# A change to a kernel

A Trainium2 kernel in raw Bass. Each change is traced through the code before it is run; then its result is given, and at the end why.

## The inputs

From the reference program:

~~~python
D_MODEL = 1024
BATCH = 1
SEQ = 512
DEPTH = 1
PLE_DIM = 256
SGU_WIDTH = D_MODEL
SGU_CHUNK = 128
SGU_GROUPS = 8
SGU_GROUP_WIDTH = SGU_WIDTH // SGU_GROUPS
V_DIM = 128
MLA_HEADS = D_MODEL // V_DIM
QK_NOPE = 128
QK_ROPE = 64
QK_DIM = QK_NOPE + QK_ROPE
Q_LORA = 384
KV_LORA = 256
ROPE_THETA = 10000.0
Q_BLOCK = 128
N_EXPERTS = 64
N_GROUPS = 8
EXPERTS_PER_GROUP = N_EXPERTS // N_GROUPS
TOPK_GROUPS = 4
TOP_K = 8
EXPERT_FF = 256
SHARED_FF = 256
ROUTED_SCALE = 2.5
NORM_EPS = 1e-6
LN_EPS = 1e-5
NEG_INF = -1e30
kernel_name = 'hybrid_sgu_mla_moe_block'
_drawn_inputs = setup_inputs
def setup_inputs(seed: int = 0) -> dict:
    key = jax.random.key(seed)
    ks = iter(jax.random.split(key, 48))
    f32 = jnp.float32
    L = DEPTH
    def nrm(shape, fan_in):
        return jax.random.normal(next(ks), shape, f32) * (fan_in ** -0.5)
    def gain(shape):
        return 1.0 + 0.05 * jax.random.normal(next(ks), shape, f32)
    def small(shape, s):
        return s * jax.random.normal(next(ks), shape, f32)
    in_width = sum(_in_sizes())
    x = jax.random.normal(next(ks), (BATCH, SEQ, D_MODEL), f32)
    p = jax.random.normal(next(ks), (L, BATCH, SEQ, PLE_DIM), f32)
    offsets = jax.random.randint(next(ks), (BATCH, 1), 0, 4096, dtype=jnp.int32)
    positions = offsets + jnp.arange(SEQ, dtype=jnp.int32)[None, :]
    return {
        'x': x,
        'p': p,
        'positions': positions,
        'g_mix': gain((L, D_MODEL)),
        'w_in': nrm((L, D_MODEL, in_width), D_MODEL),
        'sgu_ln_g': gain((L, SGU_WIDTH)),
        'sgu_ln_b': small((L, SGU_WIDTH), 0.02),
        'sgu_w': nrm((L, SGU_GROUPS, SGU_CHUNK, SGU_CHUNK), SGU_CHUNK),
        'sgu_b': small((L, SGU_GROUPS, SGU_CHUNK), 0.02),
        'mla_g_qa': gain((L, Q_LORA)),
        'mla_w_qb': nrm((L, Q_LORA, MLA_HEADS * QK_DIM), Q_LORA),
        'mla_g_kva': gain((L, KV_LORA)),
        'mla_w_kvb': nrm((L, KV_LORA, MLA_HEADS * (QK_NOPE + V_DIM)), KV_LORA),
        'qk_g_q_nope': gain((L, QK_NOPE)),
        'qk_g_k_nope': gain((L, QK_NOPE)),
        'qk_g_q_rope': gain((L, QK_ROPE)),
        'qk_g_k_rope': gain((L, QK_ROPE)),
        'w_o': nrm((L, D_MODEL, D_MODEL), D_MODEL),
        'g_ffn': gain((L, D_MODEL)),
        'w_router': nrm((L, D_MODEL, N_EXPERTS), D_MODEL),
        'b_router': small((L, N_EXPERTS), 0.01),
        'w_exp_gate': nrm((L, N_EXPERTS, D_MODEL, EXPERT_FF), D_MODEL),
        'w_exp_up': nrm((L, N_EXPERTS, D_MODEL, EXPERT_FF), D_MODEL),
        'w_exp_down': nrm((L, N_EXPERTS, EXPERT_FF, D_MODEL), EXPERT_FF),
        'w_sh_gate': nrm((L, D_MODEL, SHARED_FF), D_MODEL),
        'w_sh_up': nrm((L, D_MODEL, SHARED_FF), D_MODEL),
        'w_sh_down': nrm((L, SHARED_FF, D_MODEL), SHARED_FF),
        'g_ple_in': gain((L, D_MODEL)),
        'w_ple_gate': nrm((L, D_MODEL, D_MODEL), D_MODEL),
        'w_ple_proj': nrm((L, PLE_DIM, D_MODEL), PLE_DIM),
        'g_ple_out': gain((L, D_MODEL)),
    }
def setup_inputs(seed=0):
    import zlib
    import numpy as np
    out = dict(_drawn_inputs(seed))
    spreads = {}
    factors = {'qk_g_q_rope': 2.764, 'g_ple_in': 8.0, 'g_ple_out': 2.88}
    for name, (base, spread) in spreads.items():
        noise = np.random.default_rng([zlib.crc32(name.encode()), seed]).standard_normal(out[name].shape)
        drawn = base * np.exp(spread * noise) if base else spread * noise
        out[name] = jnp.asarray(drawn.astype(out[name].dtype))
    for name, factor in factors.items():
        out[name] = (out[name] * factor).astype(out[name].dtype)
    return out
~~~

## The kernel

This version passes the check below. Parts that the changes do not touch are left out, as marked.

~~~python
import concourse.bass as bass
from concourse import mybir
from contextlib import ExitStack
import numpy as np
def hybrid_block_kernel(nc, a, out):
    F32, F32R, BF16 = mybir.dt.float32, mybir.dt.float32r, mybir.dt.bfloat16
    I32, U32 = mybir.dt.int32, mybir.dt.uint32
    ALU, ACT, AX = mybir.AluOpType, mybir.ActivationFunctionType, mybir.AxisListType
    P = 128
    SEQ, D = a["x"].shape[1], a["x"].shape[2]
    NT, KD = SEQ // P, D // P
    PLE = a["p"].shape[3]
    G = a["sgu_w"].shape[1]
    QL, KVL = a["mla_w_qb"].shape[1], a["mla_w_kvb"].shape[1]
# ... lines 15 to 17 left out
    E = a["w_router"].shape[2]
    FF = a["w_exp_gate"].shape[3]
# ... lines 20 to 22 left out
    EPS, LN_EPS, THETA = 1e-6, 1e-5, 10000.0
    BIG = 1e30
    LAT = QL + KVL + ROPE
    KQ, KKV, KF = QL // P, KVL // P, FF // P
    OFF_U, OFF_V, OFF_LAT, OFF_GA, OFF_GB = 0, D, 2 * D, 2 * D + LAT, 3 * D + LAT
    NA = H * NT
    RING = 4
    WGU, WDN = KD * 2 * FF, KF * D
    WEXP = WGU + WDN
    NS = P
    NPASS_MAX = -(-SEQ // NS)
    Q_LOOP = (E - 8) // RING
    DE = D + E
# ... lines 36 to 42 stand in the diff
        def sb(name, width, dt=F32):
# ... lines 44 to 49 left out
        def sem(name):
            return ctx.enter_context(nc.semaphore(name))
        bank = [ctx.enter_context(nc.psum_tensor(f"bank{i}", [P, 512], F32)) for i in range(8)]
        def v2(t, at, x, y):
            return t[:, at:at + x * y].rearrange("p (x y) -> p x y", x=x)
        def v3(t, at, x, y, z):
            return t[:, at:at + x * y * z].rearrange("p (x y z) -> p x y z", x=x, y=y)
        xr_ = sb("resid", NT * D)
# ... lines 58 to 62 left out
        (win0, win0_r), (win1, win1_r) = sb2("win0", 4096), sb2("win1", 4096)
        win, win_r = (win0, win1), (win0_r, win1_r)
        ya_ = sb("ya", 2 * DE + 2 * D)
        ya = v2(ya_, 0, NT, D)
        xg = [ya_[:, i * DE:(i + 1) * DE] for i in range(2)]
        yo = [ya_[:, 2 * DE + i * D:2 * DE + (i + 1) * D] for i in range(2)]
        arena, arena_r = sb2("arena", RING * WEXP)
# ... lines 70 to 101 left out
        probs = [arena[:, o_qc + i * SEQ:o_qc + (i + 1) * SEQ] for i in range(2)]
        probsT = [arena[:, o_qc + (2 + i) * SEQ:o_qc + (3 + i) * SEQ] for i in range(2)]
        otmp = [arena[:, o_otmp + i * P:o_otmp + (i + 1) * P] for i in range(2)]
        lng, lnb = arena[:, o_sq:o_sq + D], arena[:, o_sq + D:o_sq + 2 * D]
# ... lines 106 to 130 stand in the diff
        work, work_r = sb2("work", 3328)
        wo_at = [(arena_r, 3 * WEXP + i * 512) for i in range(WEXP // 512)] + [(work_r, D + i * 512) for i in range(4)]
        wo_hi = [[t_[:, o:o + 512] for t_, o in wo_at[c * KD:(c + 1) * KD]] for c in range(2)]
        x_hi = v2(work_r, D, KD, P)
        sg = work[:, 2 * D:2 * D + FF]
        a_ = [work[:, 2 * D + FF * (1 + i):2 * D + FF * (2 + i)] for i in range(2)]
# ... lines 137 to 149 stand in the diff
        invf = sb("inv_freq", HR)[:, :]
# ... lines 151 to 156 left out
        sm = sb("small", 208)
# ... lines 158 to 174 left out
        st = [sm[:, 44 + 4 * i:48 + 4 * i] for i in range(8)]
        ssl, msl = sm[:, 76:88], sm[:, 88:100]
# ... lines 177 to 183 left out
        rt_sc = v2(work, D, NT, E)
# ... lines 185 to 199 left out
        ld_late = sem("late_loaded")
        ld_p, ld_pj, wo_hi_r, wo_lo_r, mT_hi = sem("p_loaded"), sem("proj_loaded"), sem("wo_hi_ready"), sem("wo_lo_ready"), sem("mT_hi_ready")
        win_ready = [sem(f"win_ready{i}") for i in range(2)]
# ... lines 203 to 205 left out
        tr_done, tr_free = sem("tr_done"), [sem(f"tr_free{i}") for i in range(2)]
        pj_done, pj_free = sem("pj_done"), [sem(f"pj_free{i}") for i in range(4)]
# ... lines 208 to 216 left out
        s_done, nm_ready, exp_done = sem("s_done"), sem("nm_ready"), sem("exp_done")
# ... lines 218 to 230 stand in the diff
        gidx_set, sidx_set, wt_ready = sem("gather_tokens_set"), sem("scatter_tokens_set"), sem("weight_ready")
# ... lines 232 to 236 left out
        dn_hi, dn_lo = sem("down_hi_ready"), sem("down_lo_ready")
# ... lines 238 to 244 stand in the diff
        T_H, T_WSP, T_LAT, T_KPE, T_Q = 0, 2 * NT, 2 * NT + 2, 2 * NT + 2 + KQ + KKV, 2 * NT + 3 + KQ + KKV
# ... lines 246 to 253 stand in the diff
        def chunk_width(w):
# ... lines 255 to 260 left out
        def last_P(w):
# ... lines 262 to 267 left out
            return P_PLE
# ... lines 269 to 275 stand in the diff
            val = b * int(E * per_expert) + c if b is not None else c
# ... lines 277 to 280 left out
        def bc(row, n):
            return row.rearrange("(o n) -> o n", o=1).broadcast_to([P, n])
        block = ctx.enter_context(nc.Block())
        @block.sync
        def _(sp):
            for t in range(NT):
                sp.dma_start(x[:, t, :], a["x"][0, t * P:(t + 1) * P, :]).then_inc(ld_x[t], 16)
            def free(w):
                sp.wait_ge(pj_done, last_P(w))
            def chunk(w, dst, src):
                if w >= 2:
                    free(w - 2)
                sp.dma_start(dst, src).then_inc(win_ready[w % 2], 16)
# ... lines 294 to 325 left out
            for c in range(2):
                w = W_WO + c
                chunk(w, v2(win[w % 2], 0, KD, 512),
                      a["w_o"][0][:, c * 512:(c + 1) * 512].rearrange("(k p) n -> p k n", p=P))
# ... lines 330 to 372 stand in the diff
                    expert_gu(q * RING + r, r, one=False)
                    sp.wait_ge(dn_done, q * RING + (r - RING + 1))
                    expert_dn(q * RING + r, r, one=False)
# ... lines 376 to 386 left out
            for c in range(2):
                sp.dma_start(g_raw[c], a["w_ple_gate"][0][:, c * 512:(c + 1) * 512].rearrange(
                    "(k p) n -> p k n", p=P)).then_inc(win_ready[c], 16)
# ... lines 390 to 401 stand in the diff
                    sp.wait_ge(g_x, 2 * t + i + 1)
# ... lines 403 to 405 left out
        def _(pool):
            steps = [0]
            def link(ins):
                steps[0] += 1
                ins.then_inc(pool_step, 1)
                pool.wait_ge(pool_step, steps[0])
# ... lines 412 to 468 left out
            for n in range(NA):
# ... lines 470 to 474 left out
                if n == 0:
                    pool.wait_ge(tr_done, T_K)
                if k == 0 and not low_part:
                    pool.wait_ge(win_ready[c], win_count(W_WO + c))
# ... lines 479 to 481 left out
                else:
                    pool.wait_ge(wo_hi_r, n // 2 + 1)
                    pool.tensor_tensor(v2(win_r[c % 2], 0, KD, 512)[:, k, :], w_, wo_hi[c][k].bitcast(F32),
# ... lines 485 to 494 stand in the diff
            last_token = pool.to_reg(SEQ - 1)
            def tokens(q, j):
                return idx[:, j:j + 1] if q is None else idx[:, bass.ds(q * RING + j, 1)]
            def gather_rows(q, j, count):
                pool.sem_inc(held, 1)
                pool.tensor_copy(gidx[j % 4][:, :], tokens(q, j)).then_inc(gidx_set, 1)
                pool.wait_ge(gidx_set, count)
                pool.sem_inc(held, 1)
# ... lines 503 to 561 left out
        def _(act):
# ... lines 563 to 588 left out
            def evac(w, t):
                act.wait_ge(pj_done, 4 * w + t + 1)
                b_ = bank[t]
                half = slice((w % 2) * 512, (w % 2 + 1) * 512)
                if w == 0:
                    act.activation(lat[:, t, 0:QL], b_[:, 0:QL], ACT.Copy)
                    act.activation(trash(t * QL, QL), b_[:, 0:QL], ACT.Square,
                                   accum_out=ssl[:, t:t + 1]).then_inc(pj_free[t], 1)
                elif w == 1:
                    act.activation(lat[:, t, QL:LAT], b_[:, 0:KVL + ROPE], ACT.Copy)
                    act.activation(trash(NT * QL + t * KVL, KVL), b_[:, 0:KVL], ACT.Square,
                                   accum_out=ssl[:, NT + t:NT + t + 1])
# ... lines 601 to 641 left out
            for s in range(9):
                if s < 8:
                    for t in range(NT):
# ... lines 645 to 656 left out
                        b_ = bank[n % 4]
# ... lines 658 to 679 left out
            for s in range(NA + 1):
                if s < NA:
# ... lines 682 to 686 left out
                    act.activation(probs[s % 2][:, 0:W], bank[s % 2][:, 0:W], ACT.Exp, bias=nm[:, s % 4:s % 4 + 1],
                                   accum_out=rs[:, s % 4:s % 4 + 1]).then_inc(exp_done, 1)
# ... lines 689 to 701 left out
            def x_rms(t):
                for half in range(2):
                    n = P_WO + 2 * t + half
                    act.wait_ge(pj_free[n % 4], n // 4 + 1)
                act.activation(h2s[t], x[:, t, :], ACT.Square, accum_out=st[0][:, t:t + 1]).then_inc(rms_sq, 1)
                act.wait_ge(rms_ms, NT + t + 1)
                act.activation(st[2][:, t:t + 1], st[1][:, t:t + 1], ACT.Sqrt).then_inc(rms_rt, 1)
            def h2T_evac(t):
                act.wait_ge(tr_done, T_h2(t) + 1)
                act.dma_start(h2_dram[t * P:(t + 1) * P, 0:D], h2s[t]).then_inc(h2_st, 16)
                act.activation(hT[:, 0:4, t * P:(t + 1) * P], bank[4][:, :].rearrange("p (k q) -> p k q", k=4),
                               ACT.Copy).then_inc(tr_free[0], 1)
            def ple_evac(n):
# ... lines 715 to 722 stand in the diff
                if t + 2 < NT:
                    mT_evac(t + 2)
# ... lines 725 to 743 stand in the diff
                    act.wait_ge(sh_a, m)
                act.activation(sg, bank[m][:, 0:FF], ACT.Silu).then_inc(sh_silu, 1)
            def sh_aT_evac(m):
                act.wait_ge(sh_at, m + 1)
                act.activation(aT[m], bank[4][:, 0:FF].rearrange("p (k q) -> p k q", k=KF),
                               ACT.Copy).then_inc(sh_aT, 1)
            def sh_out(m, b0):
                act.wait_ge(sh_dn, m + 1)
# ... lines 752 to 759 stand in the diff
            sh_gate(3)
# ... lines 761 to 763 left out
            act.wait_ge(sum_st, 16 * NT)
# ... lines 765 to 771 stand in the diff
                if not free or 1 <= j <= E:
# ... lines 773 to 776 left out
                    act.activation(aT_hi[n % 2], bank[4][:, 0:FF].rearrange("p (k q) -> p k q", k=KF),
                                   ACT.Copy).then_inc(at_hi, 1)
# ... lines 779 to 786 stand in the diff
                        cols = slice(2 * FF * i, 2 * FF * (i + 1))
                        act.activation(gu_hi[n % 2][:, :, cols], gu_w[n % RING][:, :, cols], ACT.Copy).then_inc(gu_hi_r, 1)
                if not free or 0 <= j < E:
# ... lines 790 to 792 left out
                    act.activation(wdn_hi[j % 2][:, 0, :], wdn[j % RING][:, 0, :], ACT.Copy).then_inc(dn_hi, 1)
# ... lines 794 to 796 left out
                    act.activation(sg, bank[2 + j % 2][:, 0:FF], ACT.Silu).then_inc(silu_done, 1)
# ... lines 798 to 804 left out
                if not free or 1 <= j <= E:
# ... lines 806 to 814 left out
                    act.activation(yo[n % 2][:, 0:512], bank[6][:, :], ACT.Copy).then_inc(y_out, 1)
                    act.activation(yo[n % 2][:, 512:1024], bank[7][:, :], ACT.Copy).then_inc(y_out, 1)
            with act.Fori(0, n_pass) as b:
                for j in range(-1, 5):
                    step(b, None, j)
                with act.Fori(0, Q_LOOP) as q:
                    for j in range(5, 5 + RING):
# ... lines 822 to 830 stand in the diff
                for half in range(2):
                    T = T_H3 + 2 * t + half
                    act.wait_ge(tr_done, T + 1)
                    if t >= 2:
                        act.wait_ge(g_done, 2 * (t - 1))
                    act.activation(h3T[0][t % 2][:, 4 * half:4 * half + 4, :],
                                   bank[4 + T % 2][:, :].rearrange("p (k q) -> p k q", k=4), ACT.Copy).then_inc(h3_hi, 1)
            def gate(t):
                for half in range(2):
                    act.wait_ge(g_done, 2 * t + half + 1)
                    if t >= 1:
# ... lines 842 to 850 stand in the diff
            act.wait_ge(f_ms, 1)
            act.activation(st[2], st[1], ACT.Sqrt).then_inc(f_rt, 1)
# ... lines 853 to 859 left out
        def _(dve):
            steps = [0]
            def link(ins):
                steps[0] += 1
                ins.then_inc(dve_step, 1)
                dve.wait_ge(dve_step, steps[0])
            def mean(dst, src, n, eps):
                return dve.tensor_scalar(dst, src, 1.0 / n, eps, ALU.mult, ALU.add)
# ... lines 868 to 1024 left out
            def mT_low(t):
                for half in range(2):
                    T = T_M + 2 * t + half
                    dve.wait_ge(mT_hi, 2 * t + half + 1)
                    ks = slice(4 * half, 4 * half + 4)
                    dve.tensor_tensor(mT[1][t % 2][:, ks, :], half_T(T), mT[0][t % 2][:, ks, :].bitcast(F32),
                                      ALU.subtract).then_inc(tr_free[T % 2], 1)
            def h2T_evac(t):
                dve.wait_ge(tr_done, T_h2(t) + 2)
                dve.tensor_copy(hT[:, 4:8, t * P:(t + 1) * P], half_T(1)).then_inc(tr_free[1], 1)
            mT_low(0)
            mT_low(1)
            for t in range(NT):
                for c in range(2):
                    n = P_WO + 2 * t + c
                    dve.wait_ge(pj_done, n + 1)
                    dst = x[:, t, c * 512:(c + 1) * 512]
                    dve.tensor_tensor(dst, dst, bank[n % 4][:, :], ALU.add).then_inc(pj_free[n % 4], 1)
                if t + 2 < NT:
                    mT_low(t + 2)
                if t >= 1:
                    h2T_evac(t - 1)
                dve.wait_ge(rms_sq, NT + t + 1)
                mean(st[1][:, t:t + 1], st[0][:, t:t + 1], D, EPS).then_inc(rms_ms, 1)
                dve.wait_ge(rms_rt, NT + t + 1)
                link(dve.reciprocal(st[3][:, t:t + 1], st[2][:, t:t + 1]))
                if t == 0:
# ... lines 1052 to 1058 stand in the diff
                    dve.wait_ge(sh_at, m - 1)
                hidden(m, None).then_inc(sh_a, 1)
            def hidden(j, w):
                up = bank[2 + j % 2][:, FF:2 * FF]
                if w is None:
# ... lines 1064 to 1069 stand in the diff
            dve.wait_ge(const_pool, 3)
            dve.wait_ge(rt_score, 1)
            link(dve.tensor_tensor(rt_sel, rt_sc, rep(brt[:, :], [P, NT, E], 1), ALU.add))
# ... lines 1073 to 1096 left out
            dve.tensor_tensor(rt_K, rt_M, rep(kcol, [P, NT, E], 2), ALU.mult).then_inc(K_ready, 1)
            link(dve.tensor_tensor(rt_sc, rt_sc, rt_M, ALU.mult))
            link(dve.tensor_reduce(rden, rt_sc, AX.X, ALU.add))
# ... lines 1100 to 1109 stand in the diff
                    for c in range(2):
# ... lines 1111 to 1115 left out
                        if b is not None:
                            dve.sem_inc(held_dve, 1)
# ... lines 1118 to 1122 left out
            def slot_tokens():
                dve.tensor_scalar(idx[:, :], slot_keys, -1.0, 4096.0, ALU.mult, ALU.add).then_inc(tab_ready, 1)
# ... lines 1125 to 1127 left out
            link(dve.tensor_reduce(cmp_[:, 0:1], counts, AX.X, ALU.max))
            lists_of()
            for i in range(1, NPASS_MAX):
                last = dve.tensor_scalar(cmp_[:, i:i + 1], cmp_[:, 0:1], float(HS * i), None, ALU.is_gt)
# ... lines 1132 to 1143 stand in the diff
            sh_hidden(3)
            def sh_out(m, b0):
                dve.wait_ge(sh_dn, m + 1)
# ... lines 1147 to 1195 left out
            with dve.Fori(0, n_pass) as b:
# ... lines 1197 to 1203 left out
                dve.wait_ge(lists_T, at(b, None, 1 / E, 2))
# ... lines 1205 to 1211 stand in the diff
                    link(dve.tensor_tensor(gt[:, sl], gt[:, sl], pnb[:, t, sl], ALU.mult))
                    dve.tensor_tensor(x[:, t, sl], x[:, t, sl], gt[:, sl], ALU.add).then_inc(g_x, 1)
            def gate_low(c, ks):
                for k in ks:
# ... lines 1216 to 1222 stand in the diff
                    dve.wait_ge(h3_hi, 2 * t + half + 1)
                    ks = slice(4 * half, 4 * half + 4)
                    dve.tensor_tensor(h3T[1][t % 2][:, ks, :], half_T(T), h3T[0][t % 2][:, ks, :].bitcast(F32),
# ... lines 1226 to 1238 stand in the diff
            dve.reciprocal(st[3], st[2]).then_inc(f_inv, 1)
            h3_low(1)
# ... lines 1241 to 1245 left out
        def _(pe):
            def transposes(T, srcs, rows=P):
                if T >= 2:
                    pe.wait_ge(tr_free[T % 2], T // 2)
                for i, src in enumerate(srcs):
                    last = pe.transpose(bank[4 + T % 2][0:rows, i * P:(i + 1) * P], src, ident[:, :])
                last.then_inc(tr_done, 1)
            def project(n, pairs, width):
                if n >= 4:
                    pe.wait_ge(pj_free[n % 4], n // 4)
                for i, (l, r) in enumerate(pairs):
                    last = pe.matmul(bank[n % 4][:, 0:width], l, r, start=(i == 0), stop=(i == len(pairs) - 1))
                return last
            def blocks(z, half):
                return [z[:, k * P:(k + 1) * P] for k in range(4 * half, 4 * half + 4)]
            def tok(t):
                return slice(t * P, (t + 1) * P)
# ... lines 1263 to 1270 left out
            def z_chunk(slot, width, free, before):
                lo = v2(win_r[slot % 2], 0, KD, width)
                for t in range(NT):
# ... lines 1274 to 1278 left out
                    for k in range(KD):
# ... lines 1280 to 1284 left out
                        b_ = bank[t][:, 0:width]
# ... lines 1286 to 1338 left out
            for s in range(NA + 2):
                if s < NA:
# ... lines 1341 to 1344 left out
                    b_ = bank[s % 2]
# ... lines 1346 to 1372 left out
            def h2_T(t):
                pe.wait_ge(h2_n, t + 1)
                for half in range(2):
                    transposes(T_h2(t) + half, blocks(h2s[t], half))
            def logits(t):
                for i in range(2):
                    pe.wait_ge(tr_free[i], T_h2(t) // 2 + 1)
                for k in range(KD):
                    last = pe.matmul(bank[7][:, t * E:(t + 1) * E], hT[:, k, tok(t)], wr[:, k * E:(k + 1) * E],
                                     start=(k == 0), stop=(k == KD - 1))
                return last
# ... lines 1384 to 1387 left out
            for t in range(NT):
                for i in range(2):
                    pe.wait_ge(tr_free[i], T_M // 2 + t + 1)
                for c in range(2):
# ... lines 1392 to 1397 left out
                    project(P_WO + 2 * t + c, pairs, 512).then_inc(pj_done, 1)
                if t + 2 < NT:
# ... lines 1400 to 1425 stand in the diff
                return last
            def hidden_T(a_buf):
                for k in range(KF):
                    last = pe.transpose(bank[4][:, k * P:(k + 1) * P], a_buf.rearrange("q (p k) -> q k p", k=KF)[:, k, :],
                                        ident[:, :])
                return last
            def down(b0, aT_buf, w):
                for half in range(2):
                    for k in range(KF):
                        last = pe.matmul(bank[b0 + half][:, :], aT_buf[:, k, :], w[:, k, half * 512:(half + 1) * 512],
                                         start=(k == 0), stop=(k == KF - 1))
                return last
            def slots_T(b):
# ... lines 1439 to 1445 stand in the diff
                if m >= 1:
                    pe.wait_ge(sh_aT, m)
                hidden_T(a_[m % 2]).then_inc(sh_at, 1)
            def sh_down(m, b0):
# ... lines 1450 to 1457 stand in the diff
            for c in range(2):
# ... lines 1459 to 1473 stand in the diff
            sh_down(2, 2)
# ... lines 1475 to 1479 left out
            def step(b, q, j):
# ... lines 1481 to 1487 left out
                if not free or 0 <= j < E:
# ... lines 1489 to 1493 left out
                    b_ = bank[2 + j % 2][:, :]
# ... lines 1495 to 1516 left out
                if not free or 1 <= j <= E:
# ... lines 1518 to 1524 left out
                    for half in range(2):
                        cols = slice(half * 512, (half + 1) * 512)
                        for k in range(KF):
                            hi, lo = aT_hi[n % 2][:, k, :], aT_lo[n % 2][:, k, :]
                            w_hi = wdn_hi[n % 2][:, k, cols]
                            b_ = bank[6 + half][:, :]
# ... lines 1531 to 1534 left out
            with pe.Fori(0, n_pass) as b:
# ... lines 1536 to 1540 left out
                for j in range(E - 3, E + 1):
# ... lines 1542 to 1547 stand in the diff
                    transposes(T_H3 + 2 * t + half, blocks(x[:, t, :], half))
            h3_T(0)
            for t in range(NT):
                for i in range(2):
                    pe.wait_ge(tr_free[i], T_H3 // 2 + t + 1)
                for half in range(2):
# ... lines 1554 to 1559 stand in the diff
                            pe.wait_ge(g_lo_r, KD * half + k + 1)
                        hi, lo = h3T[0][t % 2][:, k, :], h3T[1][t % 2][:, k, :]
                        b_ = bank[2 * (t % 2) + half][:, :]
# ... lines 1563 to 1585 left out
~~~

## The check

Each version is built for the chip and then run in the instruction-level simulator with its race detector on. The run must end, and the outputs must be finite and agree with the reference within bounds. A version can fail by a data race, a semaphore race, a deadlock, NaN or inf, wrong values, a read of memory that it has not written, or a refusal by the build. The simulator fills memory that was never written with NaN and refuses most reads of bytes that still belong to an earlier tile.

## Change 1, to the kernel above

~~~diff
--- before.py
+++ after.py
@@ -36,7 +36,6 @@
     HS = NS // 2
     ROUNDS = HS // 8
     h2_dram = nc.dram_tensor("h2_rows", (SEQ, DE), F32, kind="Internal").ap()
-    pn_dram = nc.dram_tensor("ple_rows", (SEQ, D), F32, kind="Internal").ap()
     sums = [nc.dram_tensor(f"moe_sum{i}", (SEQ, D), F32, kind="Internal").ap() for i in range(2)]
     ctx = ExitStack()
     with ctx:
@@ -106,25 +105,24 @@
         kpeT = arena[:, o_kpeT:o_kpeT + SEQ]
         tabq = [v2(arena, o_tab + i * NT * HR, NT, HR) for i in range(4)]
         tabk = [v2(arena, o_tab + (4 + i) * NT * HR, NT, HR) for i in range(4)]
-        wpj = v2(arena, 0, PLE // P, D)
-        pT = v2(arena, PLE // P * D, PLE // P, SEQ)
-        o_psq = PLE // P * (D + SEQ)
+        RB = [r * WEXP for r in (1, 3, 2, 0)]
+        pbuf, wpj, pT = v2(xr_, 0, NT, PLE), v2(xr_, D, PLE // P, D), v2(xr_, 3 * D, PLE // P, SEQ)
+        psq = [arena[:, RB[3] + WGU + i * 512:RB[3] + WGU + (i + 1) * 512] for i in range(4)]
         mT = [[v2(arena_r, WEXP + (2 * part + i) * D, KD, P) for i in range(2)] for part in range(2)]
         z2 = 2 * WEXP
-        gffn, gpo = arena[:, z2:z2 + D], arena[:, z2 + D:z2 + 2 * D]
+        gffn, gpo = arena[:, z2:z2 + D], arena[:, RB[1] + WGU:RB[1] + WGU + D]
         h2s = [arena[:, z2 + (2 + i) * D:z2 + (3 + i) * D] for i in range(4)]
-        wgu = [arena[:, r * WEXP:r * WEXP + WGU].rearrange("p (g k f) -> p k g f", g=2, k=KD)
-               for r in range(RING)]
-        wdn = [v2(arena, r * WEXP + WGU, KF, D) for r in range(RING)]
-        wdn_lo = [v2(arena_r, r * WEXP + WGU, KF, D) for r in range(RING)]
+        wdn = [v2(arena, r + WGU, KF, D) for r in RB]
+        wdn_lo = [v2(arena_r, r + WGU, KF, D) for r in RB]
         wdn_hi = [v2(hT_r_, i * WDN, KF, D) for i in range(2)]
-        pnb, odd = v2(arena, 2 * 4096, NT, D), v2(arena, 4 * 4096, NT, D)
-        g_raw = [v2(arena, c * 4096, KD, 512) for c in range(2)]
-        g_lo = [v2(arena_r, c * 4096, KD, 512) for c in range(2)]
+        pnb, odd = v2(arena, RB[2], NT, D), v2(arena, RB[3], NT, D)
+        even = [arena[:, RB[r] + WGU + i * D:RB[r] + WGU + (i + 1) * D] for r in (0, 2) for i in range(2)]
+        g_raw = [v2(arena, RB[c], KD, 512) for c in range(2)]
+        g_lo = [v2(arena_r, RB[c], KD, 512) for c in range(2)]
         g_hi = [v2(win_r[c], 0, KD, 512) for c in range(2)]
         NPR = KD // 2
-        gu_w = [v2(arena, r * WEXP, 2, KD * FF) for r in range(RING)]
-        gu_lo = [v2(arena_r, r * WEXP, 2, KD * FF) for r in range(RING)]
+        gu_w = [v2(arena, r, 2, KD * FF) for r in RB]
+        gu_lo = [v2(arena_r, r, 2, KD * FF) for r in RB]
         gu_hi = [v2(win_r[i], 0, 2, KD * FF) for i in range(2)]
         x_lo = v2(sb2("x_low", D)[1], 0, KD, P)
         h3T = [[v2(hT_r_, (2 * part + i) * D, KD, P) for i in range(2)] for part in range(2)]
@@ -137,13 +135,12 @@
         aT = [v2(work, 2 * D + FF * (3 + i), KF, P) for i in range(2)] + [v2(work, SEQ + FF * i, KF, P) for i in range(2)]
         aT_hi = [v2(work_r, 2 * D + FF * (3 + i), KF, P) for i in range(2)]
         aT_lo = [v2(work_r, SEQ + FF * i, KF, P) for i in range(2)]
-        pbuf = v2(work, 0, NT, PLE)
         rt = [v3(work, 2 * D + i * 256, NT, 2, HR) for i in range(2)]
         qrot = [v3(work, i * 512, NT, 2, ROPE) for i in range(2)]
         kprot = v3(work, 512, NT, 2, ROPE)
         latT_lo = [hT_r_[:, k * SEQ:(k + 1) * SEQ] for k in range(KQ)] + [work_r[:, D + k * SEQ:D + (k + 1) * SEQ] for k in range(KKV)]
         ang = [v2(work, D + i * P, NT, HR) for i in range(6)]
-        h3 = [arena[:, 3 * 4096 + i * D:3 * 4096 + (i + 1) * D] for i in range(NT)]
+        h3 = [ya[:, i, :] for i in range(NT)]
         gt = work[:, 2 * D:3 * D]
         ident, ones = sb("ident", P), sb("ones", P)
         identb, negmask = sb("identb", P, BF16), sb("negmask", P, BF16)
@@ -218,13 +215,14 @@
         pt_done, pt_ready, pv_done = sem("pt_done"), sem("pt_ready"), sem("pv_done")
         o_ready, ya_add = sem("o_ready"), sem("ya_add")
         ple_ms, ple_rt, ple_n = sem("ple_ms"), sem("ple_rt"), sem("ple_n")
-        h2_n, h2_st, pn_st = sem("h2_n"), sem("h2_stored"), sem("pn_stored")
+        h2_n, h2_st = sem("h2_n"), sem("h2_stored")
         rt_logit, rt_score, m_ready = sem("rt_logit"), sem("rt_score"), sem("m_ready")
         K_ready, KT_done, w_ready, w_st = sem("keys_ready"), sem("keys_T_done"), sem("combine_ready"), sem("combine_stored")
         lists_ready, lists_T, tab_ready, tab_read = sem("lists_ready"), sem("lists_T_done"), sem("slot_tokens_ready"), sem("slot_tokens_read")
         nb_ready = sem("nb_ready")
         sh_gu, sh_silu, sh_a, sh_at, sh_aT, sh_dn = (sem(f"sh_{n}") for n in ("gu", "silu", "a", "at", "aT", "dn"))
         sh_y_act, sh_y_dve = sem("sh_y_act"), sem("sh_y_dve")
+        gath_end = sem("gathers_ended")
         held, held_dve, tops_step = sem("held"), sem("held_dve"), sem("tops_step")
         w_gu = [sem(f"w_gu{r}") for r in range(RING)]
         w_dn = [sem(f"w_dn{r}") for r in range(RING)]
@@ -238,7 +236,8 @@
         dn_done, y_out = sem("dn_done"), sem("y_evac")
         sum_st, sum_odd_st, pass_ready = sem("sum_started"), sem("sum_odd_started"), sem("pass_ready")
         x_sum = sem("x_sum")
-        sum_ld, pn_ld = [sem(f"sum_loaded{t}") for t in range(NT)], [sem(f"pn_loaded{t}") for t in range(NT)]
+        sum_ld = [sem(f"sum_loaded{t}") for t in range(NT)]
+        ld_gpo = sem("ple_gain_loaded")
         f_sq, f_ms, f_rt, f_inv = sem("f_sq"), sem("f_ms"), sem("f_rt"), sem("f_inv")
         g_hi_r, g_lo_r, h3_hi = sem("gate_hi_ready"), sem("gate_lo_ready"), sem("h3_hi_ready")
         g_done, g_sig, g_x, out_st = sem("g_done"), sem("g_sig"), sem("g_x"), sem("out_stored")
@@ -246,8 +245,8 @@
         T_K = T_Q + 3 * (H // 2)
         T_M = T_K + H
         T_H2 = T_M + 2 * NT
-        T_P = T_H2 + 2 * (NT - 1)
-        T_H3 = T_P + PLE // P + 2
+        T_P = T_H2 + 2 * NT
+        T_H3 = T_P + PLE // P
         assert T_H3 % 2 == 0 and T_H2 % 2 == 0
         P_SGU, P_Q, P_KV, P_WO, P_PLE = 40, 48, 64, 80, 88
         W_Q, W_KV, W_WO, W_SHGU, W_SHDN, W_GATE = 10, 14, 18, 20, 21, 22
@@ -269,7 +268,7 @@
         def win_count(w):
             return 16 * (w // 2 + 1) + (16 if w % 2 == 0 and w >= W_SHGU else 0)
         def T_h2(t):
-            return T_H2 + 2 * t if t < NT - 1 else T_P + PLE // P
+            return T_H2 + 2 * t
         def step_T(s):
             return T_Q + 3 * (s + 1) if s < 4 else T_K + 2 * (s - 3)
         def at(b, q, per_expert, c):
@@ -330,43 +329,42 @@
             def expert_gu(e, r, one=True):
                 for g, name in enumerate(("w_exp_gate", "w_exp_up")):
                     src = a[name][0][e] if one else a[name][0][bass.ds(e, 1)].rearrange("o d f -> (o d) f")
-                    sp.dma_start(arena[:, r * WEXP + g * KD * FF:r * WEXP + (g + 1) * KD * FF],
+                    sp.dma_start(arena[:, RB[r] + g * KD * FF:RB[r] + (g + 1) * KD * FF],
                                  src.rearrange("(p k) f -> p (k f)", p=P)).then_inc(w_gu[r], 16)
             def expert_dn(e, r, one=True):
                 src = a["w_exp_down"][0][e] if one else a["w_exp_down"][0][bass.ds(e, 1)].rearrange("o d f -> (o d) f")
-                sp.dma_start(arena[:, r * WEXP + WGU:(r + 1) * WEXP],
+                sp.dma_start(arena[:, RB[r] + WGU:RB[r] + WEXP],
                              src.rearrange("(p k) f -> p (k f)", p=P)).then_inc(w_dn[r], 16)
             sp.wait_ge(ya_add, NA)
             sp.wait_ge(kp_rot, 1)
             sp.dma_start(gffn, bc(a["g_ffn"][0], D)).then_inc(ld_late, 16)
-            sp.dma_start(gpo, bc(a["g_ple_out"][0], D)).then_inc(ld_late, 16)
-            sp.dma_start(pbuf, a["p"][0, 0].rearrange("(t q) n -> q t n", q=P)).then_inc(ld_p, 16)
-            sp.dma_start(wpj, a["w_ple_proj"][0].rearrange("(k p) n -> p k n", p=P)).then_inc(ld_pj, 16)
-            free(W_SHGU - 2)
             for g, name in enumerate(("w_sh_gate", "w_sh_up")):
-                sp.dma_start(win0[:, g * KD * FF:(g + 1) * KD * FF],
+                sp.dma_start(arena[:, RB[3] + g * KD * FF:RB[3] + (g + 1) * KD * FF],
                              a[name][0].rearrange("(p k) f -> p (k f)", p=P)).then_inc(win_ready[0], 16)
-            chunk(W_SHDN, win1[:, 0:WDN],
-                  a["w_sh_down"][0].rearrange("(p k) f -> p (k f)", p=P))
+            sp.dma_start(arena[:, RB[3] + WGU:RB[3] + WEXP],
+                         a["w_sh_down"][0].rearrange("(p k) f -> p (k f)", p=P)).then_inc(win_ready[1], 16)
+            free(W_SHDN - 2)
+            expert_gu(0, 0)
             expert_gu(1, 1)
+            expert_dn(0, 0)
             expert_dn(1, 1)
             for t in range(NT):
                 sp.wait_ge(h2_n, t + 1)
                 sp.dma_start(sums[0][t * P:(t + 1) * P, :], x[:, t, :]).then_inc(sum_st, 16)
-            for i in range(4):
-                sp.wait_ge(pj_free[i], P_PLE // 4 + 2)
-            expert_gu(0, 0)
-            expert_dn(0, 0)
-            expert_gu(3, 3)
-            expert_dn(3, 3)
             sp.wait_ge(h2_st, 16 * NT)
-            sp.wait_ge(tr_done, T_H3)
-            sp.wait_ge(ple_n, NT)
+            sp.wait_ge(tr_done, T_P)
             expert_gu(2, 2)
             expert_dn(2, 2)
+            sp.wait_ge(sh_gu, NT)
+            expert_gu(3, 3)
+            sp.wait_ge(sh_dn, NT)
+            expert_dn(3, 3)
             for t, (y_, n) in enumerate(((sh_y_act, 1), (sh_y_act, 2), (sh_y_dve, 1), (sh_y_dve, 2))):
                 sp.wait_ge(y_, n)
                 sp.dma_start(sums[1][t * P:(t + 1) * P, :], x[:, t, :]).then_inc(sum_odd_st, 16)
+            sp.wait_ge(sum_odd_st, 16 * NT)
+            sp.dma_start(pbuf, a["p"][0, 0].rearrange("(t q) n -> q t n", q=P)).then_inc(ld_p, 16)
+            sp.dma_start(wpj, a["w_ple_proj"][0].rearrange("(k p) n -> p k n", p=P)).then_inc(ld_pj, 16)
             with sp.Fori(1, E // RING) as q:
                 for r in range(RING):
                     sp.wait_ge(gu_done, q * RING + (r - RING + 1))
@@ -390,12 +388,12 @@
             for i in range(2):
                 sp.wait_ge(scat[i], n_pass * (16 * E // 2))
             for t in range(NT):
-                sp.dma_start(x[:, t, :], sums[0][t * P:(t + 1) * P, :]).then_inc(sum_ld[t], 16)
+                sp.dma_start(even[t], sums[0][t * P:(t + 1) * P, :]).then_inc(sum_ld[t], 16)
                 sp.dma_start(odd[:, t, :], sums[1][t * P:(t + 1) * P, :]).then_inc(sum_ld[t], 16)
+            sp.dma_start(gpo, bc(a["g_ple_out"][0], D)).then_inc(ld_gpo, 16)
             for i in range(2):
                 sp.wait_ge(gath[i], n_pass * (16 * E // 2) + 16)
-            for t in range(NT):
-                sp.dma_start(pnb[:, t, :], pn_dram[t * P:(t + 1) * P, :]).then_inc(pn_ld[t], 16)
+            sp.sem_inc(gath_end, 1)
             for t in range(NT):
                 for i in range(2):
                     sl = slice(i * 512, (i + 1) * 512)
@@ -485,10 +483,6 @@
                                        ALU.subtract).then_inc(wo_lo_r, 1)
             pool.wait_ge(w_ready, 1)
             pool.dma_start(h2_dram.rearrange("(t q) c -> q t c", q=P)[:, :, D:DE], rt_sc).then_inc(w_st, 16)
-            for t in range(NT):
-                pool.wait_ge(ple_n, t + 1)
-                pool.dma_start(pn_dram[t * P:(t + 1) * P, :], ya[:, t, :]).then_inc(pn_st, 16)
-            pool.wait_ge(pn_st, 16 * NT)
             pool.wait_ge(h2_st, 16 * NT)
             pool.wait_ge(w_st, 16)
             pool.wait_ge(nb_ready, 1)
@@ -715,8 +709,8 @@
                 t, half = divmod(n, 2)
                 act.wait_ge(pj_done, P_PLE + n + 1)
                 b_ = bank[(P_PLE + n) % 4]
-                act.activation(ya[:, t, half * 512:(half + 1) * 512], b_[:, :], ACT.Copy)
-                act.activation(arena[:, o_psq + (n % 4) * 512:o_psq + (n % 4 + 1) * 512], b_[:, :], ACT.Square, accum_out=ssl[:, n:n + 1]).then_inc(pj_free[(P_PLE + n) % 4], 1)
+                act.activation(pnb[:, t, half * 512:(half + 1) * 512], b_[:, :], ACT.Copy)
+                act.activation(psq[n % 4], b_[:, :], ACT.Square, accum_out=ssl[:, n:n + 1]).then_inc(pj_free[(P_PLE + n) % 4], 1)
             mT_evac(0)
             mT_evac(1)
             for t in range(NT):
@@ -725,19 +719,6 @@
                 x_rms(t)
                 if t >= 1:
                     h2T_evac(t - 1)
-            for k in range(PLE // P):
-                T = T_P + k
-                act.wait_ge(tr_done, T + 1)
-                act.activation(pT[:, k, :], bank[4 + T % 2][:, :], ACT.Copy).then_inc(tr_free[T % 2], 1)
-            for n in range(4):
-                ple_evac(n)
-            h2T_evac(NT - 1)
-            for n in range(4, 6):
-                ple_evac(n)
-            act.wait_ge(rt_logit, 1)
-            act.activation(rt_sc, bank[7][:, 0:NT * E].rearrange("p (t e) -> p t e", t=NT), ACT.Sigmoid).then_inc(rt_score, 1)
-            for n in range(6, 2 * NT):
-                ple_evac(n)
             def sh_gate(m):
                 act.wait_ge(sh_gu, m + 1)
                 if m >= 1:
@@ -752,8 +733,9 @@
                 act.activation(x[:, m, 0:512], bank[b0][:, :], ACT.Copy)
                 act.activation(x[:, m, 512:1024], bank[b0 + 1][:, :], ACT.Copy).then_inc(sh_y_act, 1)
             sh_gate(0)
-            act.wait_ge(ple_ms, 1)
-            act.activation(st[6], st[5], ACT.Sqrt).then_inc(ple_rt, 1)
+            h2T_evac(NT - 1)
+            act.wait_ge(rt_logit, 1)
+            act.activation(rt_sc, bank[7][:, 0:NT * E].rearrange("p (t e) -> p t e", t=NT), ACT.Sigmoid).then_inc(rt_score, 1)
             sh_gate(1)
             sh_gate(2)
             sh_aT_evac(0)
@@ -765,7 +747,6 @@
             sh_out(0, 6)
             sh_aT_evac(3)
             sh_out(1, 0)
-            act.wait_ge(pn_st, 16 * NT)
             n_pass = act.value_load(nb_i, min_val=1, max_val=NPASS_MAX)
             def step(b, q, j):
                 free = q is None
@@ -779,8 +760,6 @@
                 if not free or 0 <= j + 1 < E:
                     n = j + 1
                     act.wait_ge(w_gu[n % RING], at(b, q, 8, 32 * (n // RING + 1)))
-                    if free and n == 1:
-                        act.wait_ge(sh_dn, NT)
                     if not free or n >= 2:
                         act.wait_ge(gu_done, at(b, q, 1, n - 1))
                     for i in range(NPR):
@@ -822,9 +801,9 @@
                         step(b, q, j)
                 for j in range(E - 3, E + 1):
                     step(b, None, j)
-            def gate_high(c):
+            def gate_high(c, ks):
                 act.wait_ge(win_ready[c], win_count(W_GATE + c))
-                for k in range(KD):
+                for k in ks:
                     act.activation(g_hi[c][:, k, :], g_raw[c][:, k, :], ACT.Copy,
                                    scale=gple[:, k:k + 1]).then_inc(g_hi_r, 1)
             def h3_evac(t):
@@ -842,9 +821,18 @@
                         act.wait_ge(g_x, 2 * (t - 1) + half + 1)
                     act.activation(gt[:, half * 512:(half + 1) * 512], bank[2 * (t % 2) + half][:, :],
                                    ACT.Sigmoid, scale=st[3][:, t:t + 1]).then_inc(g_sig, 1)
-            gate_high(0)
+            for k in range(PLE // P):
+                T = T_P + k
+                act.wait_ge(tr_done, T + 1)
+                act.activation(pT[:, k, :], bank[4 + T % 2][:, :], ACT.Copy).then_inc(tr_free[T % 2], 1)
+            for n in range(2 * NT):
+                gate_high(0, [n])
+                ple_evac(n)
             h3_evac(0)
-            gate_high(1)
+            gate_high(1, range(KD))
+            act.wait_ge(ple_ms, 1)
+            act.activation(st[6], st[5], ACT.Sqrt).then_inc(ple_rt, 1)
+            act.wait_ge(gath_end, 1)
             for t in range(NT):
                 act.wait_ge(x_sum, t + 1)
                 act.activation(h3[t], x[:, t, :], ACT.Square, accum_out=st[0][:, t:t + 1]).then_inc(f_sq, 1)
@@ -1052,7 +1040,6 @@
                     dve.wait_ge(ld_late, 32)
                 dve.scalar_tensor_tensor(h2s[t].rearrange("q (k p) -> q p k", k=KD), by_block(x[:, t, :]),
                                          st[3][:, t:t + 1], by_block(gffn), ALU.mult, ALU.mult).then_inc(h2_n, 1)
-            h2T_evac(NT - 1)
             def sh_hidden(m):
                 dve.wait_ge(sh_silu, m + 1)
                 if m >= 2:
@@ -1064,6 +1051,8 @@
                     return dve.tensor_tensor(a_[j % 2], sg, bank[j][:, FF:2 * FF], ALU.mult)
                 return dve.scalar_tensor_tensor(a_[j % 2], sg, w, up, ALU.mult, ALU.mult)
             link(dve.memset(low, 0.0))
+            sh_hidden(0)
+            h2T_evac(NT - 1)
             for g in range(1, NG):
                 last = dve.memset(low[:, g, 0:g], 1.0)
             link(last)
@@ -1100,10 +1089,7 @@
             link(dve.reciprocal(rden, rden))
             link(dve.tensor_scalar(rden, rden, ROUTED, None, ALU.mult))
             dve.tensor_tensor(rt_sc, rt_sc, rep(rden, [P, NT, E], 2), ALU.mult).then_inc(w_ready, 1)
-            dve.wait_ge(pj_free[3], P_PLE // 4 + 2)
-            link(dve.tensor_reduce(st[4], v2(sm, 76, NT, 2), AX.X, ALU.add))
-            mean(st[5], st[4], D, EPS).then_inc(ple_ms, 1)
-            sh_hidden(0)
+            sh_hidden(1)
             def tops_of(b, rounds):
                 for i in rounds:
                     best = tops_[:, 8 * i:8 * i + 8]
@@ -1132,12 +1118,6 @@
             link(last)
             link(dve.tensor_reduce(cmp_[:, 0:1], cmp_[:, 1:NPASS_MAX], AX.X, ALU.add))
             dve.tensor_scalar(nb_i, cmp_[0:1, 0:1], 1.0, None, ALU.add).then_inc(nb_ready, 1)
-            sh_hidden(1)
-            dve.wait_ge(ple_rt, 1)
-            link(dve.reciprocal(st[7], st[6]))
-            for t in range(NT):
-                dve.scalar_tensor_tensor(ya[:, t, :], ya[:, t, :], st[7][:, t:t + 1], gpo,
-                                         ALU.mult, ALU.mult).then_inc(ple_n, 1)
             sh_hidden(2)
             dve.wait_ge(lists_T, 1)
             slot_tokens()
@@ -1205,7 +1185,11 @@
                 dve.wait_ge(tab_read, at(b, None, 1 / E, 1))
                 slot_tokens()
             def gated(t):
-                dve.wait_ge(pn_ld[t], 16)
+                if t == 0:
+                    dve.wait_ge(ple_rt, 1)
+                    link(dve.reciprocal(st[7], st[6]))
+                    dve.wait_ge(ld_gpo, 16)
+                link(dve.scalar_tensor_tensor(pnb[:, t, :], pnb[:, t, :], st[7][:, t:t + 1], gpo, ALU.mult, ALU.mult))
                 for half in range(2):
                     dve.wait_ge(g_sig, 2 * t + half + 1)
                     sl = slice(half * 512, (half + 1) * 512)
@@ -1216,7 +1200,6 @@
                     dve.wait_ge(g_hi_r, KD * c + k + 1)
                     dve.scalar_tensor_tensor(g_lo[c][:, k, :], g_raw[c][:, k, :],
                                              gple[:, k:k + 1], g_hi[c][:, k, :].bitcast(F32), ALU.mult, ALU.subtract).then_inc(g_lo_r, 1)
-            gate_low(0, range(KD))
             def h3_low(t):
                 for half in range(2):
                     T = T_H3 + 2 * t + half
@@ -1226,13 +1209,20 @@
                                       ALU.subtract).then_inc(tr_free[T % 2], 1)
             def add_odd(t):
                 dve.wait_ge(sum_ld[t], 32)
-                dve.tensor_tensor(x[:, t, :], x[:, t, :], odd[:, t, :], ALU.add).then_inc(x_sum, 1)
+                dve.tensor_tensor(x[:, t, :], even[t], odd[:, t, :], ALU.add).then_inc(x_sum, 1)
+            gate_low(0, range(5))
+            dve.wait_ge(tr_done, T_P + PLE // P)
             add_odd(0)
+            gate_low(0, range(5, KD))
+            dve.wait_ge(pj_free[3], P_PLE // 4 + 2)
+            link(dve.tensor_reduce(st[4], v2(sm, 76, NT, 2), AX.X, ALU.add))
+            mean(st[5], st[4], D, EPS).then_inc(ple_ms, 1)
+            dve.wait_ge(pj_done, P_PLE + 2 * NT)
+            h3_low(0)
             add_odd(1)
-            h3_low(0)
+            gate_low(1, range(KD))
             add_odd(2)
             add_odd(3)
-            gate_low(1, range(KD))
             dve.wait_ge(f_sq, NT)
             mean(st[1], st[0], D, EPS).then_inc(f_ms, 1)
             dve.wait_ge(f_rt, 1)
@@ -1400,26 +1390,11 @@
                     merged_T(t + 2)
                 if t >= 1:
                     h2_T(t - 1)
-            logits(0)
-            logits(1)
-            pe.wait_ge(ld_p, 16)
-            for k in range(PLE // P):
-                transposes(T_P + k, [pbuf[:, t, k * P:(k + 1) * P] for t in range(NT)])
-            logits(2)
-            for i in range(2):
-                pe.wait_ge(tr_free[i], T_P // 2 + 1)
-            pe.wait_ge(ld_pj, 16)
-            for n in range(2 * NT):
-                if n == 4:
-                    h2_T(NT - 1)
-                if n == 6:
-                    logits(NT - 1).then_inc(rt_logit, 1)
-                t, half = divmod(n, 2)
-                project(P_PLE + n, [(pT[:, k, tok(t)], wpj[:, k, half * 512:(half + 1) * 512])
-                                    for k in range(PLE // P)], 512).then_inc(pj_done, 1)
+            for t in range(NT - 1):
+                logits(t)
             pe.wait_ge(win_ready[0], win_count(W_SHGU))
-            shgu = win0[:, 0:WGU].rearrange("p (g k f) -> p k g f", g=2, k=KD)
-            shdn = v2(win1, 0, KF, D)
+            shgu = arena[:, RB[3]:RB[3] + WGU].rearrange("p (g k f) -> p k g f", g=2, k=KD)
+            shdn = wdn[3]
             def gate_up(bk, xT, w):
                 for k in range(KD):
                     last = pe.matmul(bk[:, :], xT[:, k, :], w[:, k], start=(k == 0), stop=(k == KD - 1))
@@ -1439,7 +1414,7 @@
                 pe.wait_ge(lists_ready, 1 if b is None else at(b, None, 1 / E, 2))
                 pe.matmul(slot_keys, lists[:, :], pair[:, :], start=True, stop=True).then_inc(lists_T, 1)
             def sh_gate_up(m):
-                pe.wait_ge(pj_free[m], P_PLE // 4 + 2)
+                pe.wait_ge(pj_free[m], P_PLE // 4)
                 gate_up(bank[m], hT[:, :, tok(m)], shgu).then_inc(sh_gu, 1)
             def sh_hidden_T(m):
                 pe.wait_ge(sh_a, m + 1)
@@ -1450,8 +1425,12 @@
                 pe.wait_ge(sh_aT, m + 1)
                 down(b0, aT[m], shdn).then_inc(sh_dn, 1)
             sh_gate_up(0)
+            h2_T(NT - 1)
+            logits(NT - 1).then_inc(rt_logit, 1)
+            sh_gate_up(1)
+            sh_gate_up(2)
             for i in range(2):
-                pe.wait_ge(tr_free[i], T_H3 // 2)
+                pe.wait_ge(tr_free[i], T_P // 2)
             pe.wait_ge(K_ready, 1)
             for c in range(2):
                 pe.transpose(KT[:, c * P:(c + 1) * P], rt_K[:, 2 * c:2 * c + 2, :].rearrange("q t e -> q (t e)"), ident[:, :])
@@ -1459,15 +1438,13 @@
                 last = pe.matmul(counts, ones[:, :], rt_M[:, 2 * c:2 * c + 2, :].rearrange("q t e -> q (t e)"),
                                  start=(c == 0), stop=(c == 1))
             last.then_inc(KT_done, 1)
-            sh_gate_up(1)
-            sh_gate_up(2)
-            slots_T(None)
             sh_hidden_T(0)
             sh_gate_up(3)
             sh_hidden_T(1)
             pe.wait_ge(win_ready[1], win_count(W_SHDN))
             pe.wait_ge(rt_score, 1)
             sh_down(0, 6)
+            slots_T(None)
             sh_hidden_T(2)
             sh_down(1, 0)
             sh_hidden_T(3)
@@ -1542,6 +1519,16 @@
                     step(b, None, j)
                 slots_T(b)
             pe.wait_ge(tab_ready, n_pass + 1)
+            pe.wait_ge(ld_p, 16)
+            for k in range(PLE // P):
+                transposes(T_P + k, [pbuf[:, t, k * P:(k + 1) * P] for t in range(NT)])
+            for i in range(2):
+                pe.wait_ge(tr_free[i], T_P // 2 + 1)
+            pe.wait_ge(ld_pj, 16)
+            for n in range(2 * NT):
+                t, half = divmod(n, 2)
+                project(P_PLE + n, [(pT[:, k, tok(t)], wpj[:, k, half * 512:(half + 1) * 512])
+                                    for k in range(PLE // P)], 512).then_inc(pj_done, 1)
             def h3_T(t):
                 pe.wait_ge(x_sum, t + 1)
                 for half in range(2):
@@ -1554,6 +1541,8 @@
                     w = W_GATE + half
                     if t >= 2:
                         pe.wait_ge(g_sig, 2 * (t - 2) + half + 1)
+                    else:
+                        pe.wait_ge(pj_free[2 * t + half], P_PLE // 4 + 2)
                     w_lo = g_lo[half]
                     for k in range(KD):
                         if t == 0:
~~~

### Trace

1. Hunks in order.
 - Setup: `pn_dram` is dropped. `RB = (6144, 18432, 12288, 0)` permutes the expert slots. `pbuf`, `wpj`, `pT` move into `xr_`, `psq` into slot 3's down part, and `gpo` into slot 1's down part. `pnb`, `odd`, `even`, `g_raw`, `g_lo` follow `RB`.
 - Work: `pbuf` leaves `work`, and `h3` moves to `ya`.
 - Semaphores: `pn_st` and `pn_ld` go; `gath_end` and `ld_gpo` come.
 - Transpose numbers: `T_P = T_H2 + 2 * NT`, `T_H3 = T_P + 2`, and `T_h2` becomes uniform.
 - Sync: the `gpo` load leaves `ld_late`; the shared weights go to slot 3; expert loads are reordered; `pbuf` and `wpj` load after the odd sums; `even` and `gpo` load at the end; `sem_inc(gath_end, 1)` is added.
 - Pool: the `pn_dram` stores go.
 - Scalar, Vector, Tensor: the PLE projection moves behind the expert loop, and shared-expert steps are reordered.

2. Sizes. WGU = 8·2·256 = 4096, WDN = 2·1024 = 2048, WEXP = 6144, and the arena is 24576 words. Slot 0 is 6144..12288, slot 1 is 18432..24576, slot 2 is 12288..18432, slot 3 is 0..6144. `mT` covers 6144..10240 (slot 0), `wo_hi` starts at 18432 (slot 1), `gffn` is 12288..13312, and `h2s` is 14336..18432 (slot 2). All are in bounds. `xr_` holds 1024 + 2048 + 1024 = 4096 words, an exact fit.

3. Transpose counts. The old `T_H3` was T_H2 + 6 + 4 = T_H2 + 10; the new one is T_H2 + 8 + 2 = T_H2 + 10. The parity assert holds. `T_h2(3) = T_H2 + 6` is even, so its first half uses bank 4 and its second bank 5, matching the Scalar and Vector evacuations.

4. Does `expert_gu(0, 0)` overwrite `mT` while it is read? It follows `free(W_SHDN - 2)`, that is `pj_done` at `last_P(19)`, the last `w_o` projection (the body of `last_P` is left out). The Vector's `mT_low` read precedes the matmuls that use its result. The same wait covers `wo_hi` under slot 1.

5. Slot 2 receives expert 2 after `h2_st >= 16 * NT` and `tr_done >= T_P`. The second means all eight `h2` transposes have run, and `gffn` was read before the last `h2_n`. Slot 3 gets gate/up after `sh_gu >= NT` and down after `sh_dn >= NT`. These close. The first shared-weight load into 0..6144 follows `ya_add` and `kp_rot`; the arena offsets `o_*` of the attention buffers are left out, so that overlap cannot be judged.

6. `ld_late`: which increments feed it now? Before, there were two printed: `sp.dma_start(gffn, ...).then_inc(ld_late, 16)` and `sp.dma_start(gpo, ...).then_inc(ld_late, 16)`, 32 in all. After, only the `gffn` line remains; `gpo` increments `ld_gpo`, and much later.
 The waiter is printed as context of the Vector hunk and is unchanged: under `if t == 0:` stands `dve.wait_ge(ld_late, 32)`. With one DMA the semaphore stops at 16.

7. Could an unseen increment supply the other 16? The old code argues against it. The old Vector read of `gpo`, `dve.scalar_tensor_tensor(ya[:, t, :], ..., gpo, ...)`, had only `ple_rt` printed in front of it, so `gpo`'s arrival was proven by the wait for 32. That wait proves both loads only when nothing else, unless it follows both of them, could have added to the semaphore by then. The Trainium skill's DMA page says that completion is not FIFO per issuing engine, and that a wait on a shared semaphore can be filled by another DMA's increments. A third unordered or earlier increment would have left `gffn` or `gpo` unproven in the passing version. An increment ordered after the wait cannot satisfy it, and none can follow both loads ahead of it now that `gpo` loads much later. So the value that the Vector engine sees at this wait is 16.

8. Follow the stop at t = 0. The Vector engine has done `mT_low(0)`, `mT_low(1)`, both additions into `x`, `mT_low(2)`, and the reciprocal. It then stops before `scalar_tensor_tensor(h2s[0]...)`, so `h2_n` stays 0.
 - Sync issues experts 0 and 1, then holds at `sp.wait_ge(h2_n, 1)`.
 - Tensor reaches `h2_T(0)` in its t = 1 trip and holds at `pe.wait_ge(h2_n, 1)`.
 - Scalar needs `rms_ms` for token tile 1 or `tr_done` for `h2T_evac(0)`; neither arrives.
 - Pool waits on `w_ready`, which the Vector engine sets much later.
 
 No printed instruction after the stop adds to `ld_late`. The stall is permanent on every schedule.

9. Remaining places, briefly. Shared start: `sh_gate_up(m)` waits `pj_free[m] >= 22`, which the projections 84..87 give. `win_count(20)` = 16·11 + 16 = 192 is still fed by two DMAs of 16, and `win_count(21)` = 176 by one. Scalar `sh_gate(0)` precedes `h2T_evac(3)`, and Vector `sh_hidden(0)` precedes its own; Tensor issues `sh_gate_up(0)` then `h2_T(3)`. No cycle there.

10. PLE at the tail. `pbuf` and `wpj` overwrite `x` after `sum_odd_st >= 16 * NT`, so the stores have read it. `add_odd(0)` rewrites `x[0]` after `tr_done >= T_P + 2`, when `pbuf` has been read. `add_odd(1)` rewrites `wpj`'s bytes after `pj_done >= P_PLE + 8`, and tiles 2 and 3 come later still. `pnb` is written into slot 2 after `pj_done` of projections that Tensor issues behind all its expert matmuls.

11. `even[t]` lies in 10240..12288 and 16384..18432, disjoint from `pnb` (12288..16384) and `g_raw[0]` (6144..10240). `gpo` at 22528 is clear of `g_raw[1]`, which ends there. `h3` in `ya` is written after `gath_end`, which Sync raises behind its waits for scatters and gathers. The Scalar, Vector and Tensor tail interleaves without a cycle: `gate_high(0,[n])` and `ple_evac(n)` feed `gate_low(0, ...)`, then `h3_evac(0)` feeds `h3_low(0)`.

12. Weighing. The memory moves that can be followed hold together. The one fault is in the semaphore arithmetic: a DMA was taken off `ld_late` while its waiter still asks for 32. It is met at the first token tile, long before any moved tail access. The expected result is a run that stops with the Vector engine on `ld_late` and the others behind `h2_n`. The remaining doubt is an increment in the lines left out.

Verdict before the run: it deadlocks (chance of passing: 7 in 100).

### Result

The version deadlocked.

~~~text
DeadlockException: Deadlock detected!
simulate(): machine quiescent with 17 timeline(s) still parked — deadlock:
  core 0 I-116: parked on SemWait { wait: SyncWait { sync_type: semaphore, id: 126, ant_name: Some("pj_done"), wait_mode: sem_ge_imm, wait_value: Some(88), wait_reg: None }, receive_overhead_ns: 0 }
  core 0 I-1729: parked on SemWait { wait: SyncWait { sync_type: semaphore, id: 129, ant_name: Some("pj_free2"), wait_mode: sem_ge_imm, wait_value: Some(21), wait_reg: None }, receive_overhead_ns: 4 }
  core 0 I-2989: parked on SemWait { wait: SyncWait { sync_type: semaphore, id: 108, ant_name: Some("late_loaded"), wait_mode: sem_ge_imm, wait_value: Some(32), wait_reg: None }, receive_overhead_ns: 7 }
[cut]
~~~

## Trying a fix

Step 6 found it. The parked `late_loaded` wait for 32 is `dve.wait_ge(ld_late, 32)`: only `gffn` now adds 16. `pj_done` 88 is Sync in `free(W_SHDN - 2)`, before step 8's `h2_n` hold; `pj_free2` 21 is Scalar's `x_rms(1)`. The message is cut there. The count must become 16.

~~~diff
--- before.py
+++ after.py
@@ -1038,5 +1038,5 @@
                 link(dve.reciprocal(st[3][:, t:t + 1], st[2][:, t:t + 1]))
                 if t == 0:
-                    dve.wait_ge(ld_late, 32)
+                    dve.wait_ge(ld_late, 16)
                 dve.scalar_tensor_tensor(h2s[t].rearrange("q (k p) -> q p k", k=KD), by_block(x[:, t, :]),
                                          st[3][:, t:t + 1], by_block(gffn), ALU.mult, ALU.mult).then_inc(h2_n, 1)
~~~

The single `gffn` DMA adds 16, so a wait for 16 still proves all of it landed before the Vector engine's first `h2s` write. `gpo` keeps its own `ld_gpo` wait in `gated(0)`. The printed shared-expert order and the PLE tail show no further cycle. The risk is a second fault hidden so far: the shared weights at 0..6144 may meet left-out attention buffers, or the tail a race. A pass is the likelier outcome. Chance of passing: 82 in 100.

The patched version passed the check.

The run confirms that the count of 16 ends the deadlock; no second fault showed in the simulator (the patched version was not run on a chip). The patch cures the fault and gives up no part of the change. "The count must become 16" is too strong: a further 16 added to `ld_late` ahead of the wait would also meet the old count. The try states the `free` reading as fact, though of the body of `last_P` only `return P_PLE` is printed; `P_PLE` is 88, so the reading is likely.

## Why change 1 failed

The rule is the code's arithmetic: a wait for at least a count ends only if the increments that can come before it reach that count. The Trainium skill's DMA page has a completed DMA bring its semaphore the full 16, and its page on debugging hangs lists unsatisfiable semaphore waits as a cause. Before the change, the second load on `ld_late` made up the count. A chip would therefore hang too (not run).

The trace in hindsight. Step 6 decided it; step 7 argued against a hidden increment, and the deadlock bears that out.

Step 8 is false on where two engines stop. "Sync issues experts 0 and 1, then holds at `sp.wait_ge(h2_n, 1)`": `free(W_SHDN - 2)` stands before both loads and, as the try reads the message, holds Sync there, so no expert is issued. "Scalar needs `rms_ms` for token tile 1 or `tr_done`": `x_rms(1)` first waits for `pj_free[2]`, and Scalar is parked there.

Step 11 is loose: `ple_evac(n)` does not feed `gate_low(0, ...)`, which waits on `g_hi_r` alone. Step 4 leaned on `last_P`, most of whose body is left out. Step 5 left the `o_*` overlap open; the patched version, which changes only the count of one wait, met no failure there in the simulator.

To carry over. When a change takes an increment off a semaphore, add up those that can still come before each wait on it and compare the sum with the count of that wait, including waits that the diff leaves as context.
